# A change to a kernel

A Trainium2 kernel in raw Bass. Each change is traced through the code before it is run; then its result is given, and at the end why.

## The inputs

From the reference program:

~~~python
D_MODEL = 1024
BATCH = 1
SEQ = 512
DEPTH = 1
CHUNK = 128
SGU_HEADS = 8
SGU_HEAD_DIM = D_MODEL // SGU_HEADS
SGU_WIDTH = SGU_HEADS * SGU_HEAD_DIM
POOL_WINDOWS = (2, 4, 8, 16)
POOL_GROUPS = len(POOL_WINDOWS)
POOL_WIDTH = D_MODEL
POOL_GROUP_DIM = POOL_WIDTH // POOL_GROUPS
N_BRANCHES = 2
SPLIT_SGU = 2 * SGU_WIDTH
SPLIT_POOL = SPLIT_SGU + POOL_WIDTH
IN_WIDTH = SPLIT_POOL + N_BRANCHES * D_MODEL
N_EXPERTS = 16
N_EXPERT_GROUPS = 4
EXPERTS_PER_GROUP = N_EXPERTS // N_EXPERT_GROUPS
TOP_K = 2
D_EXPERT = D_MODEL // 2
N_MOD = 6
EPS = 1e-6
kernel_name = 'hybrid_sgu_pool_grouped_moe_adaln'
_drawn_inputs = setup_inputs
def setup_inputs(seed: int = 0) -> dict:
    key = jax.random.key(seed)
    ks = jax.random.split(key, 24)
    f32 = jnp.float32
    nrm = lambda k, shape, s: jax.random.normal(k, shape, f32) * s
    L, D = DEPTH, D_MODEL
    return {
        'x': nrm(ks[0], (BATCH, SEQ, D), 1.0),
        'c': nrm(ks[1], (BATCH, D), 1.0),
        'w_ada': nrm(ks[2], (L, D, N_MOD * D), 0.5 * D ** -0.5),
        'b_ada': nrm(ks[3], (L, N_MOD * D), 0.02),
        'norm_mix_g': 1.0 + nrm(ks[4], (L, D), 0.02),
        'w_in': nrm(ks[5], (L, D, IN_WIDTH), D ** -0.5),
        'v_norm_g': 1.0 + nrm(ks[6], (L, SGU_WIDTH), 0.02),
        'sgu_w': nrm(ks[7], (L, SGU_HEADS, CHUNK, CHUNK), CHUNK ** -0.5),
        'sgu_b': 1.0 + nrm(ks[8], (L, SGU_HEADS, CHUNK), 0.1),
        'pool_w': nrm(ks[9], (L, POOL_GROUPS, POOL_GROUP_DIM, POOL_GROUP_DIM), POOL_GROUP_DIM ** -0.5),
        'pool_scale': 1.0 + nrm(ks[10], (L, POOL_WIDTH), 0.1),
        'w_branch_a': nrm(ks[11], (L, SGU_WIDTH, D), SGU_WIDTH ** -0.5),
        'w_branch_b': nrm(ks[12], (L, POOL_WIDTH, D), POOL_WIDTH ** -0.5),
        'w_out': nrm(ks[13], (L, D, D), D ** -0.5),
        'norm_ffn_g': 1.0 + nrm(ks[14], (L, D), 0.02),
        'router_w': nrm(ks[15], (D, N_EXPERTS), D ** -0.5),
        'router_bias': nrm(ks[16], (N_EXPERTS,), 0.01),
        'w_exp_gate': nrm(ks[17], (L, N_EXPERTS, D, D_EXPERT), D ** -0.5),
        'w_exp_up': nrm(ks[18], (L, N_EXPERTS, D, D_EXPERT), D ** -0.5),
        'w_exp_down': nrm(ks[19], (L, N_EXPERTS, D_EXPERT, D), D_EXPERT ** -0.5),
        'final_norm_g': 1.0 + nrm(ks[20], (D,), 0.02),
    }
def setup_inputs(seed=0):
    import zlib
    import numpy as np
    out = dict(_drawn_inputs(seed))
    spreads = {}
    factors = {'norm_mix_g': 6.159,
     'v_norm_g': 17.753,
     'final_norm_g': 8.116,
     'norm_ffn_g': 8.0,
     'router_bias': 4.248}
    for name, (base, spread) in spreads.items():
        noise = np.random.default_rng([zlib.crc32(name.encode()), seed]).standard_normal(out[name].shape)
        drawn = base * np.exp(spread * noise) if base else spread * noise
        out[name] = jnp.asarray(drawn.astype(out[name].dtype))
    for name, factor in factors.items():
        out[name] = (out[name] * factor).astype(out[name].dtype)
    return out
~~~

## The kernel

This version passes the check below. Parts that the changes do not touch are left out, as marked.

~~~python
from contextlib import ExitStack
import concourse.bass as bass
from concourse import mybir
F32 = mybir.dt.float32
F32R = mybir.dt.float32r
I32 = mybir.dt.int32
ALU = mybir.AluOpType
ACT = mybir.ActivationFunctionType
AX_X = mybir.AxisListType.X
ds = bass.ds
P = 128
SEQ = 512
NT = SEQ // P
D = 1024
ND = D // P
NH = 8
E = 16
EG = 4
FE = D // 2
NF = FE // P
WINDOWS = (2, 4, 8, 16)
EPS = 1e-6
CH = 2048
CC = CH // ND
RING_A = 4
RING = 6
V0, U0, P0, G0, O0 = 0, 4, 8, 12, 28
M0 = 32
RAW_ADA = 8
RAW_V = RAW_ADA
RAW_G = RAW_V + G0
ADA_PLACE = (0, 1, 2, 3, 5, 6, 8, 9)
V_PLACE = (4, 7, 10, 11)
V_SPLIT = (0, 2, 1, 3)
RAW_O = RAW_G + 32
TILES_MAX = E + 8
LAST_BANK = 2
SKIP = 2048
FIN_X = (4, 5, 6, 8)
def tokens_moe_kernel(nc, A, out):
    w_ada = A["w_ada"][0].rearrange("(k p) n -> p k n", p=P)
    w_in = A["w_in"][0].rearrange("(k p) n -> p k n", p=P)
    w_a = A["w_branch_a"][0].rearrange("(k p) n -> p k n", p=P)
    w_b = A["w_branch_b"][0].rearrange("(k p) n -> p k n", p=P)
    w_out = A["w_out"][0].rearrange("(k p) n -> p k n", p=P)
    w_gate = A["w_exp_gate"][0].rearrange("e (k p) f -> e p k f", p=P)
    w_up = A["w_exp_up"][0].rearrange("e (k p) f -> e p k f", p=P)
    w_down = A["w_exp_down"][0].rearrange("e (k p) n -> e p k n", p=P)
    x_rows = A["x"][0].rearrange("(t p) d -> p t d", p=P)
    out_rows = out[0].rearrange("(t p) d -> p t d", p=P)
    hf_dram = nc.dram_tensor("hf_rows", (SEQ, D), F32, kind="Internal").ap()
    y_dram = nc.dram_tensor("expert_rows", (2 * SEQ, D), F32, kind="Internal").ap()
    hf_out = hf_dram.rearrange("(t p) d -> p t d", p=P)
    y_pairs = y_dram.rearrange("(t p two) d -> t p (two d)", p=P, two=2)
    ctx = ExitStack()
    with ctx:
        def sb(name, shape, dt=F32):
            return ctx.enter_context(nc.sbuf_tensor(name, shape, dt))
        def sem(name):
            return ctx.enter_context(nc.semaphore(name))
        ps = ctx.enter_context(nc.psum_tensor("ps", [P, 8, 512], F32))
        ident = sb("ident", [P, P])
        ones = sb("ones", [P, P])
        before = sb("before", [P, P])
# ... lines 65 to 67 left out
        with nc.sbuf_tensor("hT", [P, 2, ND, SEQ], F32R) as hT:
# ... lines 69 to 71 left out
        aT_last = hgT[:, :, 0:NF, :]
        with nc.sbuf_tensor("below_tail", [P, 3 * D], F32), nc.sbuf_tensor("tail_sel", [P, 2, SEQ], F32R) as tail_sel:
            pass
        with nc.sbuf_tensor("below_sel", [P, 3 * D], F32), nc.sbuf_tensor("sel", [P, NT, P], F32R) as sel:
            pass
        work = sb("work", [P, 5 * D])
        mx = sb("mx", [P, NT * D])
        tmp = sb("tmp", [P, 2 * D])
        iota1 = sb("iota1", [P, P])
        router = sb("router", [P, ND, E])
        cols = sb("cols", [P, 48])
        c_silu = sb("c_silu", [P, ND])
        mod_cols = sb("mod_cols", [P, 16])
        gain = sb("gain", [P, ND])
        stats = sb("stats", [P, 32])
        nrm = sb("nrm", [P, 2 * NT + 1])
        fin_rms = sb("fin_rms", [P, 1])
        eps_col = sb("eps_col", [P, 1])
        root = sb("root", [P, NT + 3])
        inv_count = sb("inv_count", [P, 16])
        bias_row = sb("bias_row", [P, E])
        order = sb("order", [P, 2, EG, EG])
        pos1 = sb("pos1", [P, NT, E])
        info = sb("info", [P, NT, E, 4], F32R)
        base = sb("base", [P, TILES_MAX])
        expert_of = sb("expert_of", [P, 32], I32)
        weights_of = sb("weights_of", [P, 2, TILES_MAX], I32)
        row_w = sb("row_w", [P, TILES_MAX])
        row_dest = sb("row_dest", [P, TILES_MAX], I32)
        tok_idx = sb("tok_idx", [P, 1], I32)
        dest_now = sb("dest_now", [P, 1], I32)
        tail_idx = sb("tail_idx", [P, 2], I32)
        tail_tok = sb("tail_tok", [P, 2])
        iota_i = sb("iota_i", [P, P], I32)
        tok_i = sb("tok_i", [P, NT], I32)
        tok_f = sb("tok_f", [P, NT])
        v = raw[:, 4:6, :].rearrange("p s c -> p (s c)")
        macc_a = raw[:, 4, :].rearrange("p (b n) -> p b n", n=512)
        xT_late = raw[:, 5, :].rearrange("p (k n) -> p k n", n=SEQ)
        macc_b = raw[:, 4:6, :].rearrange("p s c -> p (s c)")
        hf = raw[:, 4:6, :].rearrange("p s (t d) -> p (s t) d", d=D)
        shf, gff = raw[:, 0, 0:D], raw[:, 0, D:2 * D]
        ya = wsplit[:, 2:4, :, :].rearrange("p s a (b n) -> p s (a b) n", n=SEQ)
# ... lines 115 to 129 left out
        y_lo = [wsplit[:, 2 + j, 1, 0:D] for j in range(2)]
        pair = [ps[:, 0:2, :], ps[:, 4:6, :], ps[:, 6:8, :], ps[:, 2:4, :]]
        scaled = raw[:, 2:4, D:2 * D]
        rows_in = sem("rows_in")
# ... lines 134 to 139 left out
        consts, pool_step, causal, cols_t, cols_ready, c_ready = map(
            sem, ("consts", "pool_step", "causal", "cols_t", "cols_ready", "c_ready"))
        maccb_zero, rms_ready, xT_saved = map(sem, ("maccb_zero", "rms_ready", "xT_saved"))
        ws_t, ws_ready, squares, xhat_ready, xT_t, mod_mm, mod_ready, gain_ready = map(
# ... lines 144 to 153 left out
        row_mm, row_ready, o_tile, x2_half = map(sem, ("row_mm", "row_ready", "o_tile", "x2_half"))
        sq2, hf_scaled, hf_ready, hf_saved, hf_t, hfT_ready, logits_mm, expd, mask_ready, pos_mm, tiles_ready = map(
            sem, ("sq2", "hf_scaled", "hf_ready", "hf_saved", "hf_t", "hfT_ready", "logits_mm", "expd", "mask_ready",
                  "pos_mm", "tiles_ready"))
        sel_ready, idx_mm, idx_ready, gathered, hg_t, hg_hi, hg_lo = map(
# ... lines 159 to 164 left out
            sem, ("y_zero", "zero_row", "hg_zero", "tail_sel_ready", "tail_hi", "tail_lo", "tail_mm"))
        y_in = [sem(f"y_in{t}") for t in range(NT)]
        x_tiles = mx[:, :].rearrange("p (t d) -> p t d", t=NT)
        u = mx[:, :].rearrange("p (m n) -> p m n", n=SEQ)
        merged = u
        z0, win_a, win_b = (mx[:, i * (16 + SEQ):(i + 1) * (16 + SEQ)] for i in range(3))
        z = (z0, tmp[:, 0:16 + SEQ])
        pooled = mx[:, 2048:4096].rearrange("p (b k n) -> p b k n", b=2, k=2)
        sig_a = tmp[:, 0:D].rearrange("p (b n) -> p b n", b=2)
        sig_b = tmp[:, D:2 * D].rearrange("p (b n) -> p b n", b=2)
        at = [0]
        def small(n):
            at[0] += n
            return rt[:, at[0] - n:at[0]]
        te_view = lambda a: a.rearrange("p (t e) -> p t e", t=NT)
        r_d, r_p, r_sel, r_top = (small(NT * E) for _ in range(4))
        r_m_all = small((NT + 1) * E)
        r_m = r_m_all[:, 0:NT * E]
        r_d3, r_p3, r_sel3, r_m3 = map(te_view, (r_d, r_p, r_sel, r_m))
        r_4, r_4b, r_4c = (small(NT) for _ in range(3))
        r_gs, r_gr = small(NT * EG), small(NT * EG)
        r_ge, r_gt = (small(NT * E * EG).rearrange("p (g a b) -> p g a b", a=EG, b=EG) for _ in range(2))
        r_cnt, r_x, r_x2, r_x3, r_cum = (small(E) for _ in range(5))
        r_le = small(TILES_MAX * E).rearrange("p (i e) -> p i e", i=TILES_MAX)
        r_n, r_first, r_wrap, r_i = (small(TILES_MAX) for _ in range(4))
        r_extra = small(1)
        sub_ready = sem("sub_ready")
        def mix_hi(act, activation, i):
            for j in range(2):
                m = 2 * (3 - i) + j
                act.wait_ge(mix_mm, 2 * i + j + 1)
                activation(yb[:, 0, m, :], ps[:, 2 * i + j, :], ACT.Copy,
                           scale=cols[:, 24 + m:25 + m]).then_inc(yb_hi, 1)
        def mix_lo(dve, V, i):
            for j in range(2):
                m = 2 * (3 - i) + j
                dve.wait_ge(yb_hi, 2 * i + j + 1)
                V.scalar_tensor_tensor(out=yb[:, 1, m, :], in0=ps[:, 2 * i + j, :], scalar=cols[:, 24 + m:25 + m],
                                       in1=yb[:, 0, m, :].bitcast(F32), op0=ALU.mult,
                                       op1=ALU.subtract).then_inc(yb_lo, 1)
        def turned(act, activation, t):
            for half in range(2):
                act.wait_ge(hf_t, 2 * t + half + 1)
                if t >= 2:
                    act.wait_ge(logits_mm, t - 1)
                activation(hfT[:, t % 2, 4 * half:4 * half + 4, :].rearrange("p k m -> p (k m)"),
                           ps[:, 5 * (t % 2) + half, :], ACT.Copy).then_inc(hfT_ready, 1)
        block = ctx.enter_context(nc.Block())
        def split_slot(n):
            if n == M0 - 1:
                return 4
            if n < U0:
                return V_SPLIT[n]
            return n % 2 if n < M0 else (n - M0 + 2) % RING
        def raw_place(n):
            if n < U0:
                r = V_PLACE[n]
            else:
                r = RAW_V + n if n < G0 else (RAW_O + n - O0 if n >= O0 else None)
            return r % RING_A, 16 * (r // RING_A + 1)
        def wait_reg(engine, semaphore, value, least=1):
            if not isinstance(value, int):
                value = engine.to_reg(value)
            engine.wait_ge(semaphore, least)
            engine.wait_ge(semaphore, value)
        @block.sync
        def _(sp):
            def load(slot, src, k):
                sp.dma_start(raw[:, slot, :].rearrange("p (k n) -> p k n", k=k), src).then_inc(landed[slot], 16)
# ... lines 234 to 240 left out
            def load_ada(i):
                block, kh = i // 2, i % 2
                c0 = D * (1 - block % 2) + 512 * (block // 2)
                load(ADA_PLACE[i] % RING_A, w_ada[:, 4 * kh:4 * kh + 4, c0:c0 + 512], 4)
            def load_v(n):
                half, kh = n % 2, n // 2
                load(V_PLACE[n] % RING_A, w_in[:, 4 * kh:4 * kh + 4, D + half * 512:D + half * 512 + 512], 4)
# ... lines 248 to 266 left out
            for t in range(NT):
                sp.dma_start(y_pairs[t].rearrange("p (a n) -> p a n", n=D),
                             wsT.unsqueeze(1).broadcast_to([P, 2, D])).then_inc(y_zero, 16)
            sp.dma_start(wnat.rearrange("p (h j) -> p h j", h=NH),
                         A["sgu_w"][0].rearrange("h i j -> i h j")).then_inc(wnat_in, 16)
# ... lines 272 to 318 left out
            def part(i, table, chunks, source):
                new = sp.value_load(weights_of[0:1, 0, ds(table, 1)], min_val=0, max_val=1)
                again = sp.value_load(weights_of[0:1, 1, ds(table, 1)], min_val=0, max_val=1)
                with sp.If(new > 0):
                    for c in chunks:
                        wait_reg(sp, lo_ready, i * 6 + (25 + c))
                        src, k = source(c)
                        load(c, src.rearrange("a p k f -> (a p) k f"), k)
                with sp.If(again > 0):
                    for c in chunks:
                        wait_reg(sp, lo_ready, i * 6 + (25 + c))
                        sp.dma_start(signal[:, c, :], A["router_bias"]).then_inc(landed[c], 16)
# ... lines 331 to 335 left out
                part(i, i, range(4), lambda c: ((w_gate if c < 2 else w_up)[ds(e, 1), :, 4 * (c % 2):4 * (c % 2) + 4, :],
                                                4))
                part(i, i - 1, range(4, RING), lambda c: (w_down[ds(e_prev, 1), :, 2 * (c - 4):2 * (c - 4) + 2, :], 2))
            e = sp.value_load(expert_of[0:1, ds(tiles - 1, 1)], min_val=0, max_val=E - 1)
            for c in range(2):
                wait_reg(sp, lo_ready, tiles * 6 + (25 + c))
                load(c, w_down[ds(e, 1), :, 2 * c:2 * c + 2, :].rearrange("a p k f -> (a p) k f"), 2)
            sp.dma_start(gfin, A["final_norm_g"].partition_broadcast(P)).then_inc(gfin_in, 16)
            for t in (1, 3):
                sp.wait_ge(fin_ready, t // 2 + 1)
                sp.dma_start(out_rows[:, t, :], x_tiles[:, t, :]).then_inc(out_done, 16)
            sp.wait_ge(out_done, 16 * NT)
        @block.gpsimd
        def _(pool):
            g = nc.gpsimd
            g.memset(wsT, 0.0).then_inc(zero_row, 1)
            g.memset(ident[:, :], 0.0)
            g.memset(ones[:, :], 1.0)
            g.memset(before[:, :], 1.0)
            g.memset(base[:, :], 0.0)
            g.memset(eps_col[:, :], EPS)
            g.memset(order[:, :, :, :], 1.0)
            g.iota(iota_i[:, :], pattern=[[1, P]], base=1, channel_multiplier=0)
            g.iota(tok_i[:, :], pattern=[[P, NT]], base=0, channel_multiplier=1).then_inc(pool_step, 1)
            pool.wait_ge(pool_step, 1)
            g.affine_select(out=ident[:, :], in_=ident[:, :], compare_op=ALU.not_equal, fill=1.0, base=0,
                            pattern=[[-1, P]], channel_multiplier=1).then_inc(consts, 1)
            g.affine_select(out=before[:, :], in_=before[:, :], compare_op=ALU.is_gt, fill=0.0, base=0,
                            pattern=[[1, P]], channel_multiplier=-1)
            g.affine_select(out=order[:, 0, :, :], in_=order[:, 0, :, :], compare_op=ALU.is_gt, fill=0.0, base=0,
                            pattern=[[1, EG], [-1, EG]], channel_multiplier=0)
            g.affine_select(out=order[:, 1, :, :], in_=order[:, 1, :, :], compare_op=ALU.is_gt, fill=0.0, base=0,
                            pattern=[[-1, EG], [1, EG]], channel_multiplier=0)
            g.tensor_copy(iota1[:, :], iota_i[:, :])
            g.tensor_copy(tok_f[:, :], tok_i[:, :]).then_inc(consts, 1)
            pool.wait_ge(wnat_in, 16)
            w_ihj = wnat.rearrange("p (h j) -> p h j", h=NH)
            g.affine_select(out=w_ihj, in_=w_ihj, compare_op=ALU.is_ge, fill=0.0, base=0,
                            pattern=[[0, NH], [-1, P]], channel_multiplier=1).then_inc(causal, 1)
            for h in range(NH):
                pool.wait_ge(ya_hi, h + 1)
                g.tensor_tensor(ya[:, 1, h, :], u[:, h, :], ya[:, 0, h, :].bitcast(F32),
                                ALU.subtract).then_inc(ya_lo, 1)
            pool.wait_ge(mix_mm, NH)
            g.memset(macc_b, 0.0).then_inc(maccb_zero, 1)
            pool.wait_ge(maccb_zero, 1)
            pool.dma_start(macc_b[0:1, :], A["b_ada"][:, 2 * D:6 * D]).then_inc(bb_in, 16)
            def gather(j):
                wait_reg(pool, idx_ready, j + 1)
                wait_reg(pool, hg_t, j, 0)
                g.indirect_dma_start(out=hg, out_offset=None, in_=hf_dram,
                                     in_offset=bass.IndirectOffsetOnAxis(ap=tok_idx[:, 0:1], axis=0),
                                     bounds_check=SEQ - 1, oob_is_err=False).then_inc(gathered, 16)
            def scatter(j):
                wait_reg(pool, y_ready, j + 1)
                wait_reg(pool, dest_ready, j + 1)
                g.indirect_dma_start(out=y_dram, out_offset=bass.IndirectOffsetOnAxis(ap=dest_now[:, 0:1], axis=0),
                                     in_=y, in_offset=None, bounds_check=2 * SEQ - 1,
                                     oob_is_err=False).then_inc(scattered, 16)
            for c in range(2):
                pool.wait_ge(hi_ready, M0 + c + 1)
                pool.wait_ge(lo_ready, M0 + c)
                g.tensor_tensor(wsplit[:, c + 2, 1, :], raw[:, c + 2, :], wsplit[:, c + 2, 0, :].bitcast(F32),
                                ALU.subtract).then_inc(lo_ready, 1)
            pool.wait_ge(row_ready, 4)
            for t in range(NT - 1):
                pool.wait_ge(hf_scaled, t + 1)
                g.tensor_tensor(hf[:, t, :], hf[:, t, :], shf, ALU.add).then_inc(hf_ready, 1)
            pool.wait_ge(hf_saved, 16 * NT)
            pool.wait_ge(logits_mm, NT)
            g.memset(hg, 0.0).then_inc(hg_zero, 1)
            pool.wait_ge(hg_zero, 1)
            for j in range(4):
                gather(j)
            pool.wait_ge(y_zero, 16 * NT)
            scatter(0)
            pool.wait_ge(tiles_ready, 1)
            tiles = pool.value_load(expert_of[0:1, 31:32], min_val=0, max_val=7) + E
            with pool.Fori(2, tiles - 1) as i:
                gather(i + 2)
                scatter(i - 1)
            wait_reg(pool, gathered, tiles * 16 + 16)
            wait_reg(pool, scattered, tiles * 16 - 32)
            for t in range(NT):
                pool.dma_start(x_tiles[:, t, :], y_pairs[t][:, 0:D], accum_op=ALU.add).then_inc(y_in[t], 16)
            for t in range(NT):
                pool.wait_ge(y_in[t], 16)
                pool.dma_start(x_tiles[:, t, :], y_pairs[t][:, D:2 * D], accum_op=ALU.add).then_inc(y_in[t], 16)
            pool.wait_ge(gfin_in, 16)
            for t in (0, 2):
                pool.wait_ge(fin_x, FIN_X[t])
                g.tensor_tensor(scaled[:, t // 2, :], x_tiles[:, t, :], gfin, ALU.mult).then_inc(fin_gain, 1)
        @block.scalar
        def _(act):
            A_ = nc.scalar.activation
            def hi(n, slot, count, used=None):
                act.wait_ge(landed[slot], count)
                if used is not None:
                    act.wait_ge(chunk_used, used)
                A_(wsplit[:, n, 0, :], raw[:, slot, :], ACT.Copy).then_inc(hi_ready, 1)
            def square_root(col, n):
                A_(root[:, 0:n], stats[:, col:col + n], ACT.Sqrt, bias=eps_col[:, 0:1],
                   scale=1.0 / D).then_inc(rooted, 1)
            def root_table(use):
                A_(root[:, NT + use:NT + use + 1], eps_col[:, :], ACT.Sqrt)
# ... lines 441 to 458 left out
            def h_affine(k):
                act.wait_ge(gain_ready, k // 4 + 1)
                x_k = ps[:, 4 + k, :] if k < 4 else xT_late[:, k - 4, :]
                A_(x_k, x_k, ACT.Identity, scale=gain[:, k:k + 1], bias=mod_cols[:, k:k + 1]).then_inc(h_aff, 1)
            def h_high(k):
                x_k = ps[:, 4 + k, :] if k < 4 else xT_late[:, k - 4, :]
                act.wait_ge(h_aff, k + 1)
                A_(hT[:, 0, k, :], x_k, ACT.Copy).then_inc(h_hi, 1)
            def h_half(k0):
                h_affine(k0)
                for k in range(k0, k0 + 4):
                    if k < k0 + 3:
                        h_affine(k + 1)
                    h_high(k)
# ... lines 473 to 528 left out
                def hi_next(j):
                    act.wait_ge(landed[(j + 1) % 4], (q * 2 + (RAW_G // 4 + 1 + (2 if j == 3 else 0))) * 16)
                    act.wait_ge(chunk_used, q * 4 + (G0 + j))
                    A_(wsplit[:, (j + 1) % 2, 0, :], raw[:, (j + 1) % 4, :], ACT.Copy).then_inc(hi_ready, 1)
# ... lines 533 to 566 left out
            def rows_hi(j):
                act.wait_ge(hg_t, j + 1)
                A_(hgT[:, 0, :, :].rearrange("p k m -> p (k m)"), ps[:, 2:4, :].rearrange("p b n -> p (b n)"),
                   ACT.Copy).then_inc(hg_hi, 1)
            def silu(i, gate_used):
                act.wait_ge(chunk_used, gate_used)
                act.wait_ge(a_ready, i)
                A_(act_g, ps[:, 0, :], ACT.Silu).then_inc(silu_ready, 1)
            def a_hi(i):
                act.wait_ge(a_trans, i + 1)
                A_(aT[:, 0, :, :].rearrange("p k m -> p (k m)"), ps[:, 4, :], ACT.Copy).then_inc(aT_hi, 1)
            def tile(i, gate_used):
                def hi_c(c):
                    act.wait_ge(landed[c], (i + (2, 2, 3, 3, 2, 2)[c] + (13 if c < 4 else 0)) * 16)
                    act.wait_ge(chunk_used, i * 6 + (31 + c))
                    A_(wsplit[:, c, 0, :], raw[:, c, :], ACT.Copy).then_inc(hi_ready, 1)
# ... lines 583 to 598 left out
            def last_hi(c):
                act.wait_ge(landed[c], tiles * 16 + 14 * 16)
                act.wait_ge(chunk_used, tiles * 6 + (25 + c))
                A_(wsplit[:, c, 0, :], raw[:, c, :], ACT.Copy).then_inc(hi_ready, 1)
# ... lines 603 to 630 left out
        def _(dve):
            V = nc.vector
            steps = [0]
            def step(ins):
                steps[0] += 1
                ins.then_inc(chain, 1)
            def done():
                dve.wait_ge(chain, steps[0])
            def lo(n, slot):
                V.tensor_tensor(wsplit[:, n, 1, :], raw[:, slot, :], wsplit[:, n, 0, :].bitcast(F32),
                                ALU.subtract).then_inc(lo_ready, 1)
            def lo_n(n, slot):
                dve.wait_ge(hi_ready, n + 1)
                lo(split_slot(n), slot)
# ... lines 645 to 661 left out
            def root_inverse(col, n, count):
                m, half, z = stats[:, col:col + n], nrm[:, 0:n], nrm[:, NT:NT + n]
                step(V.tensor_scalar(half, m, -0.5 / D, -0.5 * EPS, ALU.mult, ALU.add))
                dve.wait_ge(rooted, count)
                step(V.reciprocal(z, root[:, 0:n]))
                done()
                step(V.tensor_tensor(m, z, z, ALU.mult))
                done()
                step(V.tensor_tensor(m, m, half, ALU.mult))
                done()
                step(V.scalar_tensor_tensor(out=m, in0=m, scalar=1.5, in1=z, op0=ALU.add, op1=ALU.mult))
                done()
            def root_inverse_1(t):
                m, half, z, q = stats[:, 24 + t:25 + t], nrm[:, 0:1], nrm[:, NT:NT + 1], nrm[:, 2 * NT:2 * NT + 1]
                step(V.tensor_scalar(half, m, -0.5 / D, -0.5 * EPS, ALU.mult, ALU.add))
                dve.wait_ge(rooted, 2 + t)
                step(V.reciprocal(z, root[:, t:t + 1]))
                done()
                step(V.scalar_tensor_tensor(out=q, in0=z, scalar=half, in1=z, op0=ALU.mult, op1=ALU.mult))
                done()
                step(V.scalar_tensor_tensor(out=m, in0=q, scalar=1.5, in1=z, op0=ALU.add, op1=ALU.mult))
                done()
            def ada(acc, slot, a):
                for k in range(ND):
                    ins = V.scalar_tensor_tensor(out=acc, in0=raw[:, slot, k * CC:(k + 1) * CC],
                                                 scalar=c_silu[:, k:k + 1], in1=acc, op0=ALU.mult, op1=ALU.add)
                    if k < ND - 1:
                        ins.then_inc(ada_step, 1)
                        dve.wait_ge(ada_step, a * (ND - 1) + (k + 1))
                    else:
                        ins.then_inc(ada_used, 1)
# ... lines 693 to 715 left out
            def modulation(h, bank):
                c = slice(4 * h, 4 * h + 4)
                c8 = slice(8 + 4 * h, 12 + 4 * h)
                dve.wait_ge(mod_mm, h + 1)
                step(V.tensor_tensor(mod_cols[:, c8], ps[:, bank, 0:4], cols[:, 40 + 4 * h:44 + 4 * h], ALU.add))
                step(V.tensor_tensor(mod_cols[:, c], ps[:, bank, 4:8], cols[:, 32 + 4 * h:36 + 4 * h], ALU.add))
                done()
                V.scalar_tensor_tensor(out=gain[:, c], in0=mod_cols[:, c8], scalar=1.0, in1=cols[:, c8],
                                       op0=ALU.add, op1=ALU.mult).then_inc(gain_ready, 1)
            def h_low(k):
                dve.wait_ge(h_hi, k + 1)
                V.tensor_tensor(hT[:, 1, k, :], ps[:, 4 + k, :] if k < 4 else xT_late[:, k - 4, :],
                                hT[:, 0, k, :].bitcast(F32), ALU.subtract).then_inc(h_lo, 1)
            dve.wait_ge(c_ready, 1)
            for i in range(4):
# ... lines 731 to 747 left out
            for n in range(V0, G0):
                if n >= U0 - 1:
                    lo_n(n + 1, (RAW_V + n + 1) % RING_A)
                if n == U0:
# ... lines 752 to 756 left out
                    for t in range(NT):
                        V.tensor_scalar(v[:, t * D:(t + 1) * D], v[:, t * D:(t + 1) * D], stats[:, 16 + t:17 + t],
                                        None, ALU.subtract).then_inc(v_centred, 1)
                    dve.wait_ge(v_square, NT)
                    inv_rms(20, NT)
                    for t in range(NT):
                        V.tensor_scalar(v[:, t * D:(t + 1) * D], v[:, t * D:(t + 1) * D], stats[:, 20 + t:21 + t],
                                        None, ALU.mult).then_inc(v_ready, 1)
                if n == P0:
                    dve.wait_ge(bsb_in, 16)
# ... lines 767 to 779 left out
                if n >= P0:
# ... lines 781 to 784 left out
                    for j in range(2):
# ... lines 786 to 801 left out
                        V.tensor_tensor(out_j[:, 0:w - 1], src[:, 16:16 + w - 1], z[j][:, 16:16 + w - 1],
                                        ALU.subtract).then_inc(pooled_ready, 1)
                        dve.wait_ge(pooled_ready, 2 * i + j + 1)
                if n > P0 + 1:
# ... lines 806 to 810 left out
            def merged_lo(k):
                dve.wait_ge(m_hi, k + 1)
                V.tensor_tensor(hT[:, 1, k, :], merged[:, k, :], hT[:, 0, k, :].bitcast(F32),
                                ALU.subtract).then_inc(m_lo, 1)
            def gate_round(q, last=False):
                def lo_next(j):
                    dve.wait_ge(hi_ready, q * 4 + (G0 + j + 2))
                    lo((j + 1) % 2, (j + 1) % 4)
                def ada_next(j):
                    dve.wait_ge(landed[j], (q * 2 + (RAW_G // 4 + 2)) * 16)
                    ada(macc_b[:, ds(q * (4 * CC) + j * CC, CC)], j, q * 4 + j)
# ... lines 822 to 870 left out
            def residual(t, half):
                b = 4 - 4 * half + t
                step(V.tensor_tensor(ps[:, b, :], ps[:, b, :], gm[:, half * 512:half * 512 + 512], ALU.mult))
                done()
                x_h = x_tiles[:, t, half * 512:half * 512 + 512]
                V.tensor_tensor(x_h, ps[:, b, :], x_h, ALU.add).then_inc(x2_half, 1)
            def normed(t):
                dve.wait_ge(sq2, t + 1)
                root_inverse_1(t)
                V.scalar_tensor_tensor(out=hf[:, t, :], in0=x_tiles[:, t, :], scalar=stats[:, 24 + t:25 + t],
                                       in1=gff, op0=ALU.mult, op1=ALU.mult).then_inc(hf_scaled, 1)
            lo_n(O0 + 3, 3)
            def mixed(t, half):
                if t < NT - 1:
                    dve.wait_ge(o_tile, 2 * t + half + 1)
                else:
                    dve.wait_ge(chunk_used, M0 - 1 + half)
                residual(t, half)
# ... lines 889 to 901 left out
            step(V.tensor_scalar(r_4c, tok_f[:, :], 2.0, float(-SKIP), ALU.mult, ALU.add))
            step(V.tensor_scalar(info[:, :, :, 0], tok_f[:, :].unsqueeze(2).broadcast_to([P, NT, E]), float(-SKIP), None,
                                 ALU.add))
            step(V.memset(r_m_all[:, NT * E:], 0.0))
            lg = ps[:, 4, 0:NT * E].rearrange("p (t e) -> p t e", t=NT)
            te = [P, NT, E]
            dve.wait_ge(logits_mm, NT)
            step(V.tensor_reduce(r_4, lg, AX_X, ALU.max))
            done()
            V.tensor_tensor(r_d3, lg, r_4.unsqueeze(2).broadcast_to(te), ALU.subtract).then_inc(sub_ready, 1)
            dve.wait_ge(expd, 1)
            step(V.tensor_reduce(r_4, r_p3, AX_X, ALU.add))
            done()
            step(V.reciprocal(r_4, r_4))
            done()
            step(V.tensor_tensor(r_p3, r_p3, r_4.unsqueeze(2).broadcast_to(te), ALU.mult))
            done()
            dve.wait_ge(bias_in, 16)
            step(V.tensor_tensor(r_sel3, r_p3, bias_row[:, :].unsqueeze(1).broadcast_to(te), ALU.add))
            done()
            def rank(values, n, result):
                pair = [P, n, EG, EG]
                mine = values.unsqueeze(3).broadcast_to(pair)
                other = values.unsqueeze(2).broadcast_to(pair)
                step(V.tensor_tensor(r_ge[:, 0:n], other, mine, ALU.is_ge))
                step(V.tensor_tensor(r_gt[:, 0:n], other, mine, ALU.is_gt))
                done()
                step(V.tensor_tensor(r_ge[:, 0:n], r_ge[:, 0:n],
                                     order[:, 0, :, :].unsqueeze(1).broadcast_to(pair), ALU.mult))
                step(V.tensor_tensor(r_gt[:, 0:n], r_gt[:, 0:n],
                                     order[:, 1, :, :].unsqueeze(1).broadcast_to(pair), ALU.mult))
                done()
                step(V.tensor_tensor(r_ge[:, 0:n], r_ge[:, 0:n], r_gt[:, 0:n], ALU.add))
                done()
                step(V.tensor_reduce(result, r_ge[:, 0:n], AX_X, ALU.add))
                done()
            ge3 = [P, NT * EG, EG]
            sel_g = r_sel.rearrange("p (g e) -> p g e", e=EG)
            top_g = r_top.rearrange("p (g e) -> p g e", e=EG)
            rank(sel_g, NT * EG, top_g)
            step(V.tensor_scalar(r_top, r_top, 2.0, None, ALU.is_lt))
            done()
            step(V.tensor_tensor(r_m, r_sel, r_top, ALU.mult))
            done()
            step(V.tensor_reduce(r_gs, r_m.rearrange("p (g e) -> p g e", e=EG), AX_X, ALU.add))
            done()
            rank(r_gs.rearrange("p (t g) -> p t g", t=NT), NT, r_gr.rearrange("p (t g) -> p t g", t=NT))
            step(V.tensor_scalar(r_gr, r_gr, 1.0, None, ALU.is_lt))
            done()
            V.tensor_tensor(r_m.rearrange("p (g e) -> p g e", e=EG), top_g,
                            r_gr.unsqueeze(2).broadcast_to(ge3), ALU.mult).then_inc(mask_ready, 1)
            dve.wait_ge(mask_ready, 1)
            step(V.tensor_tensor(r_p, r_p, r_m, ALU.mult))
            step(V.tensor_tensor(r_d3, r_m3, iota1[:, 0:E].unsqueeze(1).broadcast_to(te), ALU.mult))
            done()
            step(V.tensor_reduce(r_4, r_p3, AX_X, ALU.add))
            step(V.tensor_reduce(r_4b, r_d3, AX_X, ALU.max))
            done()
            step(V.reciprocal(r_4, r_4))
            step(V.tensor_tensor(r_d3, r_d3, r_4b.unsqueeze(2).broadcast_to(te), ALU.is_equal))
            done()
            step(V.tensor_tensor(r_p3, r_p3, r_4.unsqueeze(2).broadcast_to(te), ALU.mult))
            step(V.tensor_tensor(info[:, :, :, 3], r_d3, r_4c.unsqueeze(2).broadcast_to(te), ALU.add))
            done()
            step(V.tensor_copy(info[:, :, :, 1], r_p3))
            done()
            step(V.tensor_tensor(info[:, :, :, 2], r_p3, info[:, :, :, 1].bitcast(F32), ALU.subtract))
            dve.wait_ge(pos_mm, 1)
            step(V.scalar_tensor_tensor(out=pos1[:, :, :], in0=ps[:, 2, 0:NT * E].rearrange("p (t e) -> p t e", t=NT),
                                        scalar=1.0, in1=r_m3, op0=ALU.add, op1=ALU.mult))
            step(V.tensor_copy(r_cnt, ps[:, 2, NT * E:NT * E + E]))
            done()
            def select(j, e):
                dve.wait_ge(idx_mm, j)
                for t in range(NT):
                    ins = V.tensor_scalar(sel[:, t, :], iota1[:, :], base[:, ds(j, 1)], pos1[:, t, ds(e, 1)],
                                          ALU.add, ALU.is_equal)
                ins.then_inc(sel_ready, 1)
            def indices(j):
                dve.wait_ge(idx_mm, j + 1)
                dve.wait_ge(gathered, j * 16)
                V.tensor_scalar(tok_idx[:, :], ps[:, 7, 0:1], float(SKIP), None, ALU.add)
                V.tensor_reduce(row_w[:, ds(j, 1)], ps[:, 7, 1:3], AX_X, ALU.add)
                V.tensor_scalar(row_dest[:, ds(j, 1)], ps[:, 7, 3:4], float(SKIP), None,
                                ALU.add).then_inc(idx_ready, 1)
            def rows_lo(j):
                dve.wait_ge(hg_hi, j + 1)
                V.tensor_tensor(hgT[:, 1, :, :].rearrange("p k m -> p (k m)"),
                                ps[:, 2:4, :].rearrange("p b n -> p (b n)"),
                                hgT[:, 0, :, :].rearrange("p k m -> p (k m)").bitcast(F32),
                                ALU.subtract).then_inc(hg_lo, 1)
            select(0, 0)
            step(V.tensor_scalar(r_x, r_cnt, float(P), None, ALU.is_gt))
            step(V.tensor_scalar(r_x2, r_cnt, float(2 * P), None, ALU.is_gt))
            step(V.tensor_scalar(r_x3, r_cnt, float(3 * P), None, ALU.is_gt))
            done()
            indices(0)
# ... lines 999 to 1040 left out
            def hidden(i, up_used):
                dve.wait_ge(silu_ready, i + 1)
                dve.wait_ge(chunk_used, up_used)
                dve.wait_ge(a_trans, i)
                V.tensor_tensor(a_t, ps[:, 1, :], act_g, ALU.mult).then_inc(a_ready, 1)
            def a_lo(i):
                dve.wait_ge(aT_hi, i + 1)
                V.tensor_tensor(aT[:, 1, :, :].rearrange("p k m -> p (k m)"), ps[:, 4, :],
                                aT[:, 0, :, :].rearrange("p k m -> p (k m)").bitcast(F32),
                                ALU.subtract).then_inc(aT_lo, 1)
            def destination(j):
                dve.wait_ge(idx_ready, j + 1)
                dve.wait_ge(scattered, j * 16)
                V.tensor_copy(dest_now[:, :], row_dest[:, ds(j, 1)]).then_inc(dest_ready, 1)
            def results(j, used):
                dve.wait_ge(chunk_used, used)
                dve.wait_ge(idx_ready, j + 1)
                dve.wait_ge(scattered, j * 16)
                V.scalar_tensor_tensor(out=y, in0=ps[:, 5:7, :].rearrange("p b n -> p (b n)"),
                                       scalar=row_w[:, ds(j, 1)], in1=gf, op0=ALU.mult,
                                       op1=ALU.mult).then_inc(y_ready, 1)
            def tile(i, e2, up_used, prev, down_used=None):
                def lo_c(c):
                    dve.wait_ge(hi_ready, i * 6 + (37 + c))
                    lo(c, c)
# ... lines 1066 to 1080 left out
            def expert_ahead(i):
                return dve.value_load(expert_of[0:1, ds(i + 2, 1)], min_val=0, max_val=E - 1)
# ... lines 1083 to 1103 left out
            V.tensor_tensor(aT_last[:, 1, :, :].rearrange("p k m -> p (k m)"), ps[:, 4, :],
                            aT_last[:, 0, :, :].rearrange("p k m -> p (k m)").bitcast(F32),
                            ALU.subtract).then_inc(aT_lo, 1)
            dve.wait_ge(chunk_used, tiles * 6 + 30)
            y_53 = ps[:, 5:7, :].rearrange("p b n -> p (b n)")
            V.scalar_tensor_tensor(out=y_53, in0=y_53, scalar=row_w[:, ds(tiles - 2, 1)], in1=gf, op0=ALU.mult,
                                   op1=ALU.mult).then_inc(y_ready, 1)
            dve.wait_ge(tail_hi, 1)
            V.tensor_tensor(y_lo[0], y_53, y_hi[0].bitcast(F32), ALU.subtract).then_inc(tail_lo, 1)
            for half in range(2):
                c = slice(half * 512, half * 512 + 512)
# ... lines 1115 to 1119 left out
                V.tensor_tensor(y_lo[1][:, c], ps[:, LAST_BANK + half, :], y_hi[1][:, c].bitcast(F32),
                                ALU.subtract).then_inc(tail_lo, 1)
            def final_sum(t, half, count):
                dve.wait_ge(tail_mm, count)
                dve.wait_ge(y_in[t], 32)
                x_h = x_tiles[:, t, half * 512:half * 512 + 512]
                V.tensor_tensor(x_h, pair[t][:, half, :], x_h, ALU.add).then_inc(fin_x, 1)
            for half in range(2):
                for t in range(NT - 1):
# ... lines 1129 to 1150 left out
        def _(pe):
            def three(out, w_hi, w_lo, m_hi_, m_lo_, first, last):
                nc.tensor.matmul(out, w_hi, m_hi_, start=first, stop=False)
                nc.tensor.matmul(out, w_hi, m_lo_, start=False, stop=False)
                return nc.tensor.matmul(out, w_lo, m_hi_, start=False, stop=last)
# ... lines 1156 to 1158 left out
            def mod_columns(h, bank):
                pe.wait_ge(ada_used, 4 * h + 4)
                for b in range(2):
                    for m in range(4):
                        mm = nc.tensor.matmul(ps[:, bank, 4 * b + m:4 * b + m + 1],
                                              macc_a[:, 2 * h + b, m * P:(m + 1) * P], ones[:, 0:1],
                                              start=True, stop=True)
                mm.then_inc(mod_mm, 1)
# ... lines 1167 to 1175 left out
            def wblock(s, part, k, width):
                return wsplit[:, s, part, k * width:(k + 1) * width]
# ... lines 1178 to 1190 left out
            def by_feature(s, moving, bank):
                for m in range(2):
                    for k in range(ND):
                        col = k * CC + m * P
                        w_hi, w_lo = wsplit[:, s, 0, col:col + P], wsplit[:, s, 1, col:col + P]
                        mm = three(ps[:, bank + m, :], w_hi, w_lo, moving[:, 0, k, :], moving[:, 1, k, :],
                                   k == 0, k == ND - 1)
                mm.then_inc(chunk_used, 1)
# ... lines 1199 to 1230 left out
            def mix(i):
                g = 3 - i
                pe.wait_ge(pooled_ready, 2 * i + 2)
                pe.wait_ge(wpool_in, 16)
                for dj in range(2):
                    for k in range(2):
                        col = (2 * g + k) * 256 + dj * P
                        mm = nc.tensor.matmul(ps[:, 2 * i + dj, :], raw[:, 4, col:col + P], pooled[:, i % 2, k, :],
                                              start=(k == 0), stop=(k == 1))
                    mm.then_inc(mix_mm, 1)
# ... lines 1241 to 1254 left out
            def row(b, bank):
                nc.tensor.matmul(ps[:, bank, :], ones[:, :], macc_b[:, b * 512:(b + 1) * 512],
                                 start=True, stop=True).then_inc(row_mm, 1)
            def out_tile(n, t):
                s, half, kh = split_slot(n), (n - O0) % 2, (n - O0) // 2
                for k in range(4):
                    kk = 4 * kh + k
                    mm = three(ps[:, 4 - 4 * half + t, :], hT[:, 0, kk, t * P:(t + 1) * P], hT[:, 1, kk, t * P:(t + 1) * P],
                               wblock(s, 0, k, 512), wblock(s, 1, k, 512), kk == 0, kk == ND - 1)
                return mm
# ... lines 1265 to 1293 left out
            def logits(t):
                for k in range(ND):
                    if k % 4 == 0:
                        pe.wait_ge(hfT_ready, 2 * t + k // 4 + 1)
                    mm = nc.tensor.matmul(ps[:, 4, t * E:(t + 1) * E], hfT[:, t % 2, k, :], router[:, k, :],
                                          start=(k == 0), stop=(k == ND - 1))
                mm.then_inc(logits_mm, 1)
            def turn_normed(t):
                pe.wait_ge(hf_ready, t + 1)
                if t < 2:
                    pe.wait_ge(x2_half, 2 * t + 4)
                else:
                    pe.wait_ge(hfT_ready, 2 * t - 2)
                for k in range(ND):
                    mm = nc.tensor.transpose(ps[:, 5 * (t % 2) + k // 4, (k % 4) * P:(k % 4 + 1) * P],
                                             hf[:, t, k * P:(k + 1) * P], ident[:, :])
                    if k % 4 == 3:
                        mm.then_inc(hf_t, 1)
# ... lines 1312 to 1315 left out
            for t in range(2, NT):
                turn_normed(t)
                logits(t)
            pe.wait_ge(mask_ready, 1)
            nc.tensor.matmul(ps[:, 2, 0:(NT + 1) * E], before[:, :], r_m_all, start=True, stop=False)
            for t in range(1, NT + 1):
# ... lines 1322 to 1324 left out
            def index(j, e):
                pe.wait_ge(sel_ready, j + 1)
                pe.wait_ge(idx_ready, j)
                for t in range(NT):
                    mm = nc.tensor.matmul(ps[:, 7, 0:4], sel[:, t, :],
                                          info[:, t, ds(e, 1), :].rearrange("p a n -> p (a n)"),
                                          start=(t == 0), stop=(t == NT - 1))
                mm.then_inc(idx_mm, 1)
            def turn(j):
                pe.wait_ge(gathered, j * 16 + 16)
                pe.wait_ge(hg_lo, j)
                for k in range(ND):
                    mm = nc.tensor.transpose(ps[:, 2 + k // 4, (k % 4) * P:(k % 4 + 1) * P],
                                             hg[:, k * P:(k + 1) * P], ident[:, :])
                mm.then_inc(hg_t, 1)
            def gate_up(i, first_chunk, slot0):
                pe.wait_ge(hg_lo, i + 1)
                for c in range(4):
                    pe.wait_ge(lo_ready, first_chunk + (c + 1))
                    for k in range(4):
                        kk = 4 * (c % 2) + k
                        mm = three(ps[:, c // 2, :], hgT[:, 0, kk, :], hgT[:, 1, kk, :],
                                   wblock(slot0 + c, 0, k, 512), wblock(slot0 + c, 1, k, 512), kk == 0, kk == ND - 1)
                    mm.then_inc(chunk_used, 1)
            def down(i, first_chunk, slot0=4, bank=5, between=None):
                pe.wait_ge(aT_lo, i + 1)
                if bank == 5:
# ... lines 1352 to 1363 left out
            def turn_hidden(i):
                pe.wait_ge(a_ready, i + 1)
                pe.wait_ge(aT_lo, i)
                for k in range(NF):
                    mm = nc.tensor.transpose(ps[:, 4, k * P:(k + 1) * P], a_t[:, k * P:(k + 1) * P], ident[:, :])
                mm.then_inc(a_trans, 1)
            def expert_ahead(i):
                return pe.value_load(expert_of[0:1, ds(i + 2, 1)], min_val=0, max_val=E - 1)
# ... lines 1372 to 1379 left out
            def tile(i, e2):
                gate_up(i, i * 6 + 30, 0)
                index(i + 2, e2)
                turn(i + 1)
                down(i - 1, i * 6 + 34)
                turn_hidden(i)
# ... lines 1386 to 1400 left out
            def tail_add(j, t, half, first, last):
                for part in range(2):
                    mm = nc.tensor.matmul(pair[t][:, half, :], tail_sel[:, j, t * P:(t + 1) * P],
                                          (y_hi, y_lo)[part][j][:, half * 512:half * 512 + 512],
                                          start=first and part == 0, stop=last and part == 1)
                return mm
# ... lines 1407 to 1417 left out
_INS = ["x", "c", "w_ada", "b_ada", "norm_mix_g", "w_in", "v_norm_g", "sgu_w", "sgu_b", "pool_w", "pool_scale",
        "w_branch_a", "w_branch_b", "w_out", "norm_ffn_g", "router_w", "router_bias",
        "w_exp_gate", "w_exp_up", "w_exp_down", "final_norm_g"]
def kernel(**inputs):
# ... lines 1422 to 1427 left out
    for name in _INS:
        a = _np.ascontiguousarray(inputs[name])
        arrays[f"in_{name}"] = a
        aps[name] = nc.dram_tensor(f"in_{name}", a.shape, _mybir.dt.from_np(a.dtype), kind="ExternalInput").ap()
    out = nc.dram_tensor("out_0", (1, SEQ, D), F32, kind="ExternalOutput").ap()
# ... lines 1433 to 1436 left out
~~~

## The check

Each version is built for the chip and then run in the instruction-level simulator with its race detector on. The run must end, and the outputs must be finite and agree with the reference within bounds. A version can fail by a data race, a semaphore race, a deadlock, NaN or inf, wrong values, a read of memory that it has not written, or a refusal by the build. The simulator fills memory that was never written with NaN and refuses most reads of bytes that still belong to an earlier tile. The race detector takes semaphore waits and drains, with what follows from them, as order. Queue order serves between TensorE's matmuls and transposes, except in the row-tile case below; on another engine it does not order a compute instruction's write after an earlier compute instruction's read, whatever the distance. It also counts as data races, when nothing orders them, two engines on one PSUM bank and 32-partition quadrant, reads included; two matmuls from different row tiles of one tiling mode into one bank and quadrant; and two Pool instructions in which different Q7 cores both read or both write the same 16 partitions, the cores being counted from each operand's start partition. A wait on an engine's compute instruction covers its earlier compute instructions. Most reads of SBUF or PSUM bytes last written under another tensor's name are refused, padding included.

## Change 1, to the kernel above

~~~diff
--- before.py
+++ after.py
@@ -36,6 +36,7 @@
 TILES_MAX = E + 8
 LAST_BANK = 2
 SKIP = 2048
+LEAST = 1.1754943508222875e-38
 FIN_X = (4, 5, 6, 8)
 def tokens_moe_kernel(nc, A, out):
     w_ada = A["w_ada"][0].rearrange("(k p) n -> p k n", p=P)
@@ -90,7 +91,7 @@
         root = sb("root", [P, NT + 3])
         inv_count = sb("inv_count", [P, 16])
         bias_row = sb("bias_row", [P, E])
-        order = sb("order", [P, 2, EG, EG])
+        beats = sb("beats", [P, EG, EG])
         pos1 = sb("pos1", [P, NT, E])
         info = sb("info", [P, NT, E, 4], F32R)
         base = sb("base", [P, TILES_MAX])
@@ -183,7 +184,7 @@
         r_d3, r_p3, r_sel3, r_m3 = map(te_view, (r_d, r_p, r_sel, r_m))
         r_4, r_4b, r_4c = (small(NT) for _ in range(3))
         r_gs, r_gr = small(NT * EG), small(NT * EG)
-        r_ge, r_gt = (small(NT * E * EG).rearrange("p (g a b) -> p g a b", a=EG, b=EG) for _ in range(2))
+        r_ge = small(NT * E * EG).rearrange("p (g a b) -> p g a b", a=EG, b=EG)
         r_cnt, r_x, r_x2, r_x3, r_cum = (small(E) for _ in range(5))
         r_le = small(TILES_MAX * E).rearrange("p (i e) -> p i e", i=TILES_MAX)
         r_n, r_first, r_wrap, r_i = (small(TILES_MAX) for _ in range(4))
@@ -354,7 +355,7 @@
             g.memset(before[:, :], 1.0)
             g.memset(base[:, :], 0.0)
             g.memset(eps_col[:, :], EPS)
-            g.memset(order[:, :, :, :], 1.0)
+            g.memset(beats[:, :, :], 1.0)
             g.iota(iota_i[:, :], pattern=[[1, P]], base=1, channel_multiplier=0)
             g.iota(tok_i[:, :], pattern=[[P, NT]], base=0, channel_multiplier=1).then_inc(pool_step, 1)
             pool.wait_ge(pool_step, 1)
@@ -362,10 +363,10 @@
                             pattern=[[-1, P]], channel_multiplier=1).then_inc(consts, 1)
             g.affine_select(out=before[:, :], in_=before[:, :], compare_op=ALU.is_gt, fill=0.0, base=0,
                             pattern=[[1, P]], channel_multiplier=-1)
-            g.affine_select(out=order[:, 0, :, :], in_=order[:, 0, :, :], compare_op=ALU.is_gt, fill=0.0, base=0,
+            g.affine_select(out=beats[:, :, :], in_=beats[:, :, :], compare_op=ALU.is_ge, fill=0.0, base=0,
+                            pattern=[[-1, EG], [1, EG]], channel_multiplier=0)
+            g.affine_select(out=beats[:, :, :], in_=beats[:, :, :], compare_op=ALU.is_ge, fill=LEAST, base=0,
                             pattern=[[1, EG], [-1, EG]], channel_multiplier=0)
-            g.affine_select(out=order[:, 1, :, :], in_=order[:, 1, :, :], compare_op=ALU.is_gt, fill=0.0, base=0,
-                            pattern=[[-1, EG], [1, EG]], channel_multiplier=0)
             g.tensor_copy(iota1[:, :], iota_i[:, :])
             g.tensor_copy(tok_f[:, :], tok_i[:, :]).then_inc(consts, 1)
             pool.wait_ge(wnat_in, 16)
@@ -923,15 +924,10 @@
                 pair = [P, n, EG, EG]
                 mine = values.unsqueeze(3).broadcast_to(pair)
                 other = values.unsqueeze(2).broadcast_to(pair)
-                step(V.tensor_tensor(r_ge[:, 0:n], other, mine, ALU.is_ge))
-                step(V.tensor_tensor(r_gt[:, 0:n], other, mine, ALU.is_gt))
-                done()
-                step(V.tensor_tensor(r_ge[:, 0:n], r_ge[:, 0:n],
-                                     order[:, 0, :, :].unsqueeze(1).broadcast_to(pair), ALU.mult))
-                step(V.tensor_tensor(r_gt[:, 0:n], r_gt[:, 0:n],
-                                     order[:, 1, :, :].unsqueeze(1).broadcast_to(pair), ALU.mult))
-                done()
-                step(V.tensor_tensor(r_ge[:, 0:n], r_ge[:, 0:n], r_gt[:, 0:n], ALU.add))
+                step(V.tensor_tensor(r_ge[:, 0:n], other, mine, ALU.subtract))
+                done()
+                step(V.tensor_tensor(r_ge[:, 0:n], r_ge[:, 0:n], beats[:, :, :].unsqueeze(1).broadcast_to(pair),
+                                     ALU.is_ge))
                 done()
                 step(V.tensor_reduce(result, r_ge[:, 0:n], AX_X, ALU.add))
                 done()
@@ -939,17 +935,15 @@
             sel_g = r_sel.rearrange("p (g e) -> p g e", e=EG)
             top_g = r_top.rearrange("p (g e) -> p g e", e=EG)
             rank(sel_g, NT * EG, top_g)
+            step(V.scalar_tensor_tensor(out=r_m, in0=r_top, scalar=2.0, in1=r_sel, op0=ALU.is_lt, op1=ALU.mult))
             step(V.tensor_scalar(r_top, r_top, 2.0, None, ALU.is_lt))
             done()
-            step(V.tensor_tensor(r_m, r_sel, r_top, ALU.mult))
-            done()
             step(V.tensor_reduce(r_gs, r_m.rearrange("p (g e) -> p g e", e=EG), AX_X, ALU.add))
             done()
             rank(r_gs.rearrange("p (t g) -> p t g", t=NT), NT, r_gr.rearrange("p (t g) -> p t g", t=NT))
-            step(V.tensor_scalar(r_gr, r_gr, 1.0, None, ALU.is_lt))
-            done()
-            V.tensor_tensor(r_m.rearrange("p (g e) -> p g e", e=EG), top_g,
-                            r_gr.unsqueeze(2).broadcast_to(ge3), ALU.mult).then_inc(mask_ready, 1)
+            V.scalar_tensor_tensor(out=r_m.rearrange("p (g e) -> p g e", e=EG),
+                                   in0=r_gr.unsqueeze(2).broadcast_to(ge3), scalar=1.0, in1=top_g, op0=ALU.is_lt,
+                                   op1=ALU.mult).then_inc(mask_ready, 1)
             dve.wait_ge(mask_ready, 1)
             step(V.tensor_tensor(r_p, r_p, r_m, ALU.mult))
             step(V.tensor_tensor(r_d3, r_m3, iota1[:, 0:E].unsqueeze(1).broadcast_to(te), ALU.mult))
~~~

### Trace

1. The diff, hunk by hunk:
 - `LEAST = 1.1754943508222875e-38`, a new constant.
 - `order` [P,2,EG,EG] (32 floats) becomes `beats` [P,EG,EG] (16 floats), SBUF.
 - `r_gt` leaves the `small` allocations inside `rt`; `r_ge` stays.
 - Pool: the memset of `order` becomes a memset of `beats`.
 - Pool: two `affine_select` on separate halves of `order` become two in place on the whole of `beats`.
 - DVE `rank`: two compares, two multiplies and an add become a subtract and an `is_ge` against `beats`.
 - DVE: `r_m` is formed by one `scalar_tensor_tensor` from `r_top` and `r_sel`, next to the in-place threshold of `r_top`; one `done()` goes.
 - DVE: the threshold of `r_gr` folds into the product that increments `mask_ready`; a `step` and a `done()` go.

2. Space. `order` frees 128 bytes and `beats` takes 64. `small` moves `at[0]` by 256 fewer floats, so later views in `rt` shift down together. The definition of `rt` is not printed, but the demand falls. No space trouble.

3. First writes. `beats` is written by `g.memset(beats[:, :, :], 1.0)` over all 16 columns, under its own name. The next marked instruction is the `tok_i` iota with `.then_inc(pool_step, 1)`, and `pool.wait_ge(pool_step, 1)` follows it. A wait on that iota covers the earlier memset. The first select therefore reads completed ones. Never-written memory is not an issue.

4. Values in `beats[a,b]`, where a is "mine" and b is "other". The first select has pattern `[[-1, EG], [1, EG]]`, so it tests b−a ≥ 0: kept at 1 there, 0 where b<a. The second has pattern `[[1, EG], [-1, EG]]`, so it tests a−b ≥ 0: kept there, LEAST where b>a.
 The result is b<a: 0; a=b: 1; b>a: LEAST. For a=1 the row is 0, 1, LEAST, LEAST.

5. Does the compare equal the old ranking? The old `order[:,0]` was 1 where a−b>0, paired with `is_ge`; `order[:,1]` was 1 where b−a>0, paired with `is_gt`. The new test is `other - mine >= beats`. At b<a this is a difference ≥ 0, which is `is_ge`. At b>a it is a difference ≥ the smallest normal, which is `is_gt` unless the difference is subnormal. On the diagonal 0 ≥ 1 is false, matching the old 0. Selection scores are probabilities plus a bias with a spread of a few hundredths, so subnormal differences are not expected. Ranks come out alike.

6. Is the second Pool select ordered behind the first? The lines are
 `g.affine_select(out=beats[:, :, :], in_=beats[:, :, :], ... fill=0.0 ...)` and then
 `g.affine_select(out=beats[:, :, :], in_=beats[:, :, :], ... fill=LEAST ...)`.
 Neither carries `.then_inc`, and no `pool.wait_ge` stands between them. The only wait above is for `pool_step` 1, already met before the first select. The `consts` increments sit on the `ident` select before and on the `tok_f` copy after.
 Access by access: select one reads and writes columns 0–15 on 128 partitions; select two does the same. Select two writes bytes that select one reads. By the check's rule, queue order outside TensorE does not order a compute instruction's write after an earlier compute instruction's read. There is also a dependent read of select one's output with nothing waited for.

7. Could the Q7 core mapping close step 6? Both operands start at partition 0, so core k handles partitions 16k to 16k+15 in each. The Trainium skill's GPSIMD page states that consecutive Pool instructions are no barrier between cores, with the stale read it describes arising across different cores; here each core meets only its own partitions. That removes the cross-core form. It does not supply a semaphore, and between compute instructions outside TensorE the stated detector accepts only waits and drains, with what follows from them. In the old code the two selects touched `order[:, 0]` and `order[:, 1]`, disjoint columns, so only the memset had to be waited for. The pair stays unordered.

8. The DVE pair after `rank(sel_g, NT * EG, top_g)`. Rank's final `done()` covers the write of `r_top`. Then
 `step(V.scalar_tensor_tensor(out=r_m, in0=r_top, ...))` reads all 64 columns of `r_top`, and
 `step(V.tensor_scalar(r_top, r_top, 2.0, None, ALU.is_lt))` writes the same 64, with `done()` only after both. With the chain count at s on entry, the first brings s+1 and the second s+2; nothing waits for s+1 in between. This is a write after a read on the Vector engine with no wait, so it is unordered under the same rule. The removed lines had the in-place threshold first, then `done()`, then the read.
 Does the Vector engine's DRAIN close it? The Trainium skill's VectorE page describes the flush as a start-to-start gap and not a data-visibility fence. It offers no semaphore order, so it does not close.

9. The remaining DVE dependencies. `r_gs` reduces `r_m` after the `done()` that follows both steps, so that read is ordered. In the second `rank`, `r_ge[:, 0:4]` is overwritten after the first rank's closing `done()`. Within `rank`, subtract, `done()`, `is_ge` in place, `done()`, reduce: each is waited for.
 The final `scalar_tensor_tensor` reads `r_gr` after rank's `done()`, reads `top_g` after the earlier one, and overwrites `r_m`, whose reader (the `r_gs` reduce) was waited for. `mask_ready` still counts 1, and PE and DVE both wait for 1.

10. Semaphore counts. `steps[0]` is counted at build time along with each `chain` increment, so dropped steps change both sides alike. `consts` still rises twice at the same places. No deadlock or semaphore race arises.

11. Legality. `beats` is SBUF fp32 on partition 0, and its broadcast form is the one `order` used. The new `scalar_tensor_tensor` inputs are SBUF, start at partition 0, and have shapes [P,64] or [P,16,4]. No PSUM operand is added. A build refusal has no basis here.

12. Weighing. Arithmetic, space and counts hold. Two places lack a required wait on every schedule: the two in-place selects on `beats`, met early on Pool, and likely the read then overwrite of `r_top`, met later on DVE. Each is a write after a read of the same bytes on a non-TensorE engine. The expected first failure is a data race, at `beats` if Pool pairs are judged as the check words them, otherwise at `r_top`.

Verdict before the run: it fails with a data race (chance of passing: 5 in 100).

### Result

The version failed with a data race.

~~~text
RaceCondition: Single-core race (core 0)
READ(beats) without proper synchronization with prior op WRITE(beats) which is Pool instruction #17, but this READ is only synchronized with Pool instructions through #14.
Prior Instruction I-496 :  PL TensorScalarAffineSelect out=[dt.float32@beats_set:[[16, 128], [1, 16]]] in=[R[Pool_zero], dt.float32@beats_set:[[16, 128], [1, 16]]] base=0 pattern=[[-1, 4], [1, 4]] channel_multiplier=0 compare_op=AluOpType.is_ge fill_value=nan 
Current Instruction I-497 :  PL TensorScalarAffineSelect out=[dt.float32@beats_set:[[16, 128], [1, 16]]] in=[R[Pool_val_8388608_498], dt.float32@beats_set:[[16, 128], [1, 16]]] base=0 pattern=[[1, 4], [-1, 4]] channel_multiplier=0 compare_op=AluOpType.is_ge fill_value=nan 
~~~

## Trying a fix

Step 6 already found this fault. The message's Pool instruction #17, I-496, is the first in-place select on `beats`; I-497 is the second, synchronized only through #14. The repair must wait for #17's completion. Step 8's unordered overwrite of `r_top` gets a wait too.

~~~diff
--- before.py
+++ after.py
@@ -365,5 +365,6 @@
                             pattern=[[1, P]], channel_multiplier=-1)
             g.affine_select(out=beats[:, :, :], in_=beats[:, :, :], compare_op=ALU.is_ge, fill=0.0, base=0,
-                            pattern=[[-1, EG], [1, EG]], channel_multiplier=0)
+                            pattern=[[-1, EG], [1, EG]], channel_multiplier=0).then_inc(pool_step, 1)
+            pool.wait_ge(pool_step, 2)
             g.affine_select(out=beats[:, :, :], in_=beats[:, :, :], compare_op=ALU.is_ge, fill=LEAST, base=0,
                             pattern=[[1, EG], [-1, EG]], channel_multiplier=0)
@@ -937,6 +938,6 @@
             rank(sel_g, NT * EG, top_g)
             step(V.scalar_tensor_tensor(out=r_m, in0=r_top, scalar=2.0, in1=r_sel, op0=ALU.is_lt, op1=ALU.mult))
+            done()
             step(V.tensor_scalar(r_top, r_top, 2.0, None, ALU.is_lt))
-            done()
             step(V.tensor_reduce(r_gs, r_m.rearrange("p (g e) -> p g e", e=EG), AX_X, ALU.add))
             done()
~~~

The second select now starts after the first completes. The threshold of `r_top` starts after its reader, and the `done()` behind the `r_gs` reduce covers it before `top_g` is read. The second `pool_step` increment follows the wait for 1, so that count is safe unless a left-out line also uses the semaphore. `chain` counts stay matched. The remaining risk is a near tie whose ranking the subtraction changes, which is improbable. Chance of passing: 92 in 100.

The patched version passed the check.

The run confirms that the wait for `pool_step` 2 clears the reported pair, and the outputs stay within bounds; the patched version was not run on a chip. The patch cures the fault and keeps the new ranking. It gives up any overlap of the two selects, and of the `r_top` threshold with its reader. No message names the `r_top` pair, so the `r_top` hunk rests on the check's printed rule.

## Why change 1 failed

The check's own statement decides the case: it takes waits and drains, with what follows from them, as order, and between compute instructions queue order serves only among TensorE's matmuls and transposes, except in the row-tile case. In the starting kernel the two selects worked on `order[:, 0, :, :]` and `order[:, 1, :, :]`, which share no bytes. Each read only what the memset had written, and `pool.wait_ge(pool_step, 1)` covered that.

Whether a chip would be harmed was not run. Both operands start at partition 0, so each core reads its own partitions, while the Trainium skill's GPSIMD page describes stale reads for partitions that a different core wrote.

The trace in hindsight. Step 6 decided it: its "dependent read of select one's output" is the reported pair.

Step 12 names only the write after a read in the pair; the message reports the read after a write, which step 6 also names.

No message names the `r_top` pair of step 8. By the check's printed rule it is unordered too: a write after an earlier read on the Vector engine, with no wait between them. The first run reported `beats` only, and the patched version mended both places at once, so step 12's "Two places lack a required wait" is shown by a run for `beats` only.

The patched version keeps the new ranking lines, so its pass supports steps 4 and 5.

To carry over. When two instructions on disjoint slices, on one engine other than TensorE, are rewritten as two in-place passes over one buffer, check that a wait or a drain orders the second behind the first. The wait may be on the first itself or on a later compute instruction of that engine; an earlier wait that covered only the memset does not reach it.
